# A change to a kernel

A Trainium2 kernel in raw Bass. Each change is traced through the code before it is run; then its result is given, and at the end why.

## The inputs

From the reference program:

~~~python
D_MODEL = 1024
BATCH = 1
SEQ = 256
DEPTH = 2
EPS = 1e-6
D_FF = 2816
CONV_WIDTH = 4
D_RG = D_MODEL // 2
RG_BLOCKS = 8
RG_C = 8.0
ML_HEADS = 4
D_ML = D_MODEL // 2
ML_HEAD_DIM = D_ML // ML_HEADS
ML_CHUNK = 128
D_AB_IN = 2 * D_RG + 4 * D_ML + 2 * ML_HEADS
NSA_HEADS = 16
NSA_GROUPS = 4
NSA_HEAD_DIM = 64
NSA_KV = NSA_GROUPS * NSA_HEAD_DIM
NSA_WIDTH = NSA_HEADS * NSA_HEAD_DIM
CMP_BLOCK = 32
CMP_STRIDE = 16
CMP_HIDDEN = 256
SEL_BLOCK = 64
SEL_TOPN = 8
WINDOW = 256
NSA_QBLOCK = 64
NSA_BRANCHES = 3
D_NSA_IN = NSA_WIDTH + 6 * NSA_KV + NSA_BRANCHES * NSA_HEADS
FORCED_SCORE = 1e6
N_EVEN = (DEPTH + 1) // 2
N_ODD = DEPTH // 2
PLE_DIM = 256
Q_BLOCK = 128
MLA_HEADS = 8
MLA_Q_LORA = 384
MLA_KV_LORA = 256
MLA_NOPE = 64
MLA_ROPE = 32
MLA_V = 64
MLA_QK = MLA_NOPE + MLA_ROPE
ROPE_THETA = 10000.0
GDN_HEADS = 4
GDN_DK = 128
GDN_DV = 128
GDN_CONV = 4
GDN_CHUNK = 64
GDN_KW = GDN_HEADS * GDN_DK
GDN_VW = GDN_HEADS * GDN_DV
GDN_CONV_CH = 2 * GDN_KW + GDN_VW
def setup_inputs(seed=0):
    out = dict(first_inputs(seed))
    for name, value in second_inputs(seed + 1).items():
        if name != "x":
            out[name + "_2"] = value
    return out
def setup_inputs(seed=0):
    import zlib
    import numpy as np
    out = dict(_drawn_inputs(seed))
    spreads = {}
    factors = {'rg_b_r': 8.0,
     'rg_b_i': 8.0,
     'ml_conv_b': 3.748,
     'ml_b_i': 200.0,
     'nsa_pe_k': 5.193,
     'nsa_k_b1': 8.0,
     'nsa_v_b1': 5.232,
     'nsa_b_gate': 2.873,
     'ln_ffn1_2': 3.174,
     'mla_q_a_norm_2': 8.0,
     'mla_kv_a_norm_2': 6.59,
     'mla_q_norm_2': 8.0,
     'mla_k_norm_2': 8.0,
     'gdn_out_norm_2': 10.957,
     'dsa_q_norm_2': 99.048,
     'dsa_k_norm_2': 31.201,
     'dsa_kidx_norm_2': 49.915,
     'ln_ffn2_2': 3.887,
     'ln_ple_2': 161.804}
    for name, (base, spread) in spreads.items():
        noise = np.random.default_rng([zlib.crc32(name.encode()), seed]).standard_normal(out[name].shape)
        drawn = base * np.exp(spread * noise) if base else spread * noise
        out[name] = jnp.asarray(drawn.astype(out[name].dtype))
    for name, factor in factors.items():
        out[name] = (out[name] * factor).astype(out[name].dtype)
    return out
~~~

## The kernel

This version passes the check below. Parts that the changes do not touch are left out, as marked.

~~~python
import numpy as np
import concourse.bass as bass
from concourse import mybir
from collections import namedtuple
from contextlib import ExitStack
F32 = mybir.dt.float32
I32 = mybir.dt.int32
R32 = mybir.dt.float32r
ALU = mybir.AluOpType
ACT = mybir.ActivationFunctionType
AX = mybir.AxisListType
MUL, ADD, SUB, MAX, MIN = ALU.mult, ALU.add, ALU.subtract, ALU.max, ALU.min
# ... lines 13 to 68 left out
    def wait_ge(self, *names):
        for name in names if self.e is not None else ():
            sem, val = self.b.at[name]
            if self.met.get(sem, 0) < val:
                self.met[sem] = val
                self.e.wait_ge(self.b.sem[sem], val)
# ... lines 75 to 79 left out
    def done(self, inst, inc, sem=None, by=1):
# ... lines 81 to 88 left out
class Vec(Lane):
    pool = False
    def tt(self, out, a, b, op, inc=None, back=1):
        self.hold(back)
        self.done(self.e and self.e.tensor_tensor(out, a, b, op), inc)
    def ts(self, out, a, s1, s2, op0, op1, inc=None, back=1):
# ... lines 95 to 99 left out
    def stt(self, out, a, s, b, op0, op1, inc=None, back=1):
        self.hold(back)
        self.done(self.e and self.e.scalar_tensor_tensor(out, a, s, b, op0, op1), inc)
    def cp(self, out, a, inc=None, back=1):
        self.hold(back)
        self.done(self.e and self.e.tensor_copy(out, a), inc)
    def rec(self, out, a, inc=None, back=1):
        self.hold(back)
        self.done(self.e and self.e.reciprocal(out, a), inc)
    def red(self, out, a, op, inc=None, back=1, negate=False):
        self.hold(back)
        self.done(self.e and self.e.tensor_reduce(out, a, AX.X, op, negate=negate), inc)
    def scan(self, out, a, b, init, op0, op1, inc=None, back=1):
        self.hold(back)
        self.done(self.e and self.e.tensor_tensor_scan(out, a, b, init, op0, op1), inc)
    def sumsq(self, junk, a, acc, inc=None, back=1):
# ... lines 116 to 118 left out
    def least(self, out, a, b, scale, acc, inc=None, back=1):
# ... lines 120 to 122 left out
    def set(self, out, v, inc=None, back=1):
        self.hold(back)
        self.done(self.e and self.e.memset(out, v), inc)
    def max8(self, out, a, inc=None, back=1):
        self.hold(back)
        self.done(self.e and self.e.max(out, a), inc)
    def strike(self, out, m, a, v, inc=None, back=1):
# ... lines 130 to 133 left out
    def rsqrt1(self, y, x, t, inc=None):
        self.tt(t, y, y, MUL)
        self.stt(t, t, 0.5, x, MUL, MUL)
        self.stt(y, t, 1.5, y, SUB, MUL, inc=inc)
    def rsqrt2(self, y, x, t, inc=None):
# ... lines 139 to 141 left out
        self.stt(y, t, 5.0, y, ADD, MUL, inc=inc)
    def rsqrt(self, y, x, t, inc=None):
# ... lines 144 to 146 left out
    def dma(self, dst, src, sem, inc=None):
        self.done(self.e and self.e.dma_start(dst, src), inc, sem, 16)
class Scal(Lane):
    def act(self, out, a, f, inc=None, back=1, **kw):
        self.hold(back)
        self.done(self.e and self.e.activation(out, a, f, **kw), inc)
    def dma(self, dst, src, sem, inc=None):
        self.done(self.e and self.e.dma_start(dst, src), inc, sem, 16)
class Mats(Lane):
    def mm(self, out, l, r, start, stop, inc=None):
# ... lines 157 to 159 left out
    def tr(self, out, a, ident, inc=None):
# ... lines 161 to 163 left out
    def mm3(self, out, lh, ll, rh, rl, start, stop, inc=None):
# ... lines 165 to 172 left out
        self.q, self.ends, self.before = list(range(len(self.aps))), [()] * len(self.aps), {}
# ... lines 174 to 176 left out
        self.before[use] = self.ends[k]
# ... lines 178 to 187 left out
def build(nc, wts, vecs, rows4, rowb, cons, rgw, xin, out):
    ctx = ExitStack()
    with ctx:
# ... lines 191 to 203 left out
        work = sb("work", [128, NW])
        ps = Banks([ctx.enter_context(nc.psum_tensor(f"ps{i}", [128, 512], F32))[:, :] for i in range(8)])
# ... lines 206 to 290 left out
        def hi(A, name, which=None):
# ... lines 292 to 299 left out
        def lo(E, name, which=None):
# ... lines 301 to 305 left out
        def hi_dve(V, name, part):
            wh, _, w = cut(name, part)
            V.wait_ge(loaded(name, part), gone(ahead(name, -2), part))
            V.cp(wh, w, inc=f"{name}:hi{part}")
# ... lines 310 to 357 left out
        def in_act(A, t, q, src, need, *free, back=1):
            A.wait_ge(need, *free)
            A.act(XH[:, 2 * q:2 * q + 2, :], src[:, 2 * q:2 * q + 2, :], ACT.Copy, inc=f"{t}.yh{q}", back=back)
        def in_dve(V, t, q, src, back=1):
# ... lines 362 to 364 left out
        def in2_act(A, t, half, src, need, *free):
            in_act(A, t, 2 * half, src, need, *free)
            in_act(A, t, 2 * half + 1, src, need, *free, back=2)
# ... lines 368 to 441 left out
            def act(A, between=None, early=None):
                def square(half, i):
                    A.wait_ge(f"{prev}.x{i}{half}")
                    A.act(SQ4[:, half, i, :], X[:, i, half * 512:half * 512 + 512], ACT.Square,
                          accum_out=n_s4[:, 2 * half + i:2 * half + i + 1], inc=(f"{t}.sq" if half else f"{t}.sqa") if i else None)
                flip_act(A, t, g, 0)
                if early:
                    early(A)
                square(0, 0)
                square(0, 1)
                if between:
                    between(A)
                square(1, 0)
                flip_act(A, t, g, 1)
                square(1, 1)
# ... lines 457 to 475 left out
            def act(A):
                norm.act(A)
                for n in range(2):
                    for i in range(2):
                        A.wait_ge(f"{t}.gx{i}{n}")
                        A.act(SQ4[:, n, i, :], quarter(n, i), ACT.Square, accum_out=n_s5[:, 2 * n + i:2 * n + i + 1],
                              inc=f"{t}.sq2" if n and i else None)
# ... lines 483 to 515 left out
        def row_dve(V, t, use=None):
            V.wait_ge(f"{t}.rb")
            V.cp(RB, ps[use or f"{t}.rb"][:, 0:256], inc=f"{t}.rbe")
        def softplus_dve(V, t, step, dst, x, t1, t2, t3, inc=None):
# ... lines 520 to 675 left out
            def act(A):
                if first:
                    wh, _, w = start_cut()
                    A.wait_ge(f"{t}.0:lda")
                    A.act(wh[:, :, 0:256], w[:, :, 0:256], ACT.Copy, inc=f"{t}.0:hia")
                    norm.act(A, early=start_act)
                else:
                    hi(A, f"{t}.0", (0, 1))
                    norm.act(A)
                hi(A, f"{t}.1", (1,) if after else (0, 1))
                for j in range(NFF):
                    nx2, b = ahead(f"{t}.{j}"), j % 2
                    if j >= NARROW:
                        A.wait_ge(f"{t}.{j}:g")
                        A.act(LW[:, b, 0:256], ps[f"{t}.g{j}"][:, 256:512], ACT.Copy, inc=f"{t}.gl{j}")
                    hi(A, nx2, (0,) if j else (0, 1))
                    A.wait_ge(f"{t}.gm{j}")
                    A.act(SG[:, b, :], GU[:, b, 0:256], ACT.Silu, inc=f"{t}.sg{j}")
                    if j < NFF - 1:
                        hi(A, f"{t}.{j}", (2,))
                    if j >= NARROW:
                        A.wait_ge(f"{t}.{j}:u")
                        A.act(LW[:, b, 256:512], ps[f"{t}.u{j}"][:, 256:512], ACT.Copy, inc=f"{t}.ul{j}")
                    if j < NFF - 1:
                        hi(A, nx2, (1,))
                    if j < NFF - 1:
                        A.wait_ge(f"{t}.h{j}")
                        if j >= 2:
                            A.wait_ge(f"{t}.{j - 2}:d")
                        A.act(HH[:, b, :], H[:, b, :], ACT.Copy, inc=f"{t}.hh{j}")
                    else:
                        split_last_act(A, 0)
                        for i in range(2):
                            A.wait_ge(f"{t}.h{j}{i}")
                            A.act(HH[:, 2, hs(i)], H[:, b, hs(i)], ACT.Copy, inc=f"{t}.hh{j}{i}")
                        split_last_act(A, 1)
                        hi(A, nx2, (1,))
                    if first:
                        params_act(A, j)
                    if t == "g1.0" and j in (6, 7):
                        A.wait_ge(f"{t}.nf")
                        A.act(X[:, j - 6, :], X[:, j - 6, :], ACT.Copy, scale=n_f[:, j - 6:j - 5], inc=f"{t}.xf{j}")
# ... lines 718 to 924 left out
        def ab_mixer(prev):
# ... lines 926 to 1154 left out
            def act(A):
# ... lines 1156 to 1229 left out
                in_act(A, t, 1, Y8, "ab.ya1", "ab_o.1")
# ... lines 1231 to 1259 left out
            def dve(V):
# ... lines 1261 to 1295 left out
                V.cp(NC, ps["ab.cl"][:, 0:8], inc="ab.nc")
# ... lines 1297 to 1310 left out
                V.cp(COL, ps["ab.col"][:, 0:16], inc="ab.col.e")
# ... lines 1312 to 1390 left out
        def nsa_mixer(prev):
# ... lines 1392 to 1407 left out
            OT = v3(buf(2048), 8)
# ... lines 1409 to 1412 left out
            NP = 16
# ... lines 1414 to 1444 left out
                    ps.give(use, f"nsa.pt{n}{e}")
            def result_pe(P, n):
                m, b = n // 2, n % 2
                a, bank = m // 4, f"nsa.O{m}"
                if not b:
                    ps.take(bank)
                    P.wait_ge("nsa.pct1", "nsa.vc.e1", "nsa_v.1.e0", "nsa_v.1.e1", *ps.free(bank))
                    P.mm(ps[bank][:, 0:256], VC[0:120, m * 128:m * 128 + 128], PCT[0:120, a, :], True, False)
                P.wait_ge(f"nsa.pt{n}0", f"nsa.pt{n}1")
                for kt in range(2):
                    for e in range(2):
                        v = VS[:, kt, b * 256 + (2 * a + e) * 64:b * 256 + (2 * a + e) * 64 + 64]
                        P.mm(ps[bank][64 * e:64 * e + 64, 128 * kt:256], v, PT[:, n % 2, e, 256 * kt:256 + 128 * kt], False,
                             b == 1 and kt == 1, inc=f"nsa.o{n}" if kt and e else None)
                if b:
                    ps.give(bank, f"nsa.ot{m}")
            def way_pe(P, q, n, i):
                hf, piece = q // 2, f"nsa_w{n}.{q // 2}"
                use = f"nsa.{'vw'[hf]}{n}{i}"
                if q % 2 == 0:
                    ps.take(use)
                    P.wait_ge(*ps.free(use))
                wh, wl = wide(piece)
                P.wait_ge(f"{piece}:lo{q % 2}", f"nsa.yl{q}")
                for j in (q % 2 * 2, q % 2 * 2 + 1):
                    kt, ws = hf * 4 + j, slice(j * 512, j * 512 + 512)
                    P.mm3(ps[use], XH[:, kt, hs(i)], XL[:, kt, hs(i)], wh[:, ws], wl[:, ws], j == 0, j == 3,
                          inc=(piece if i else f"{piece}:i0") if j == 3 else f"{piece}:a" if i and j == 1 else None)
                if q % 2:
                    ps.give(use, f"nsa.{('xe', 'x')[hf]}{i}{n}")
            def heads_pe(P):
                for n in range(NP + 3):
                    if n < NP:
                        scores_pe(P, n)
                    if n in (1, 2):
                        values_pe(P, 1, n - 1)
                    if 2 <= n < NP + 2:
                        turn_pe(P, n - 2)
                    if n >= 3:
                        result_pe(P, n - 3)
                    if n == 0:
                        values_pe(P, 0, 1)
                        ps.take("nsa.ct")
                        P.wait_ge("nsa.pc0", "nsa.pc1", *ps.free("nsa.ct"))
                        for i in range(2):
                            for a in range(2):
                                P.tr(ps["nsa.ct"][0:120, a * 256 + i * 128:a * 256 + i * 128 + 128], PC[:, i, a * 120:a * 120 + 120], IDN,
                                     inc="nsa.ct" if i and a else None)
                        ps.give("nsa.ct", "nsa.pct1")
                    if n in (9, 10):
                        way_pe(P, 0, 0, n - 9)
                    if n == 13:
                        way_pe(P, 1, 0, 0)
                        way_pe(P, 1, 0, 1)
                    if n in (14, 15):
                        way_pe(P, 0, 1, n - 14)
                        way_pe(P, 1, 1, n - 14)
                    if n in (17, 18):
                        way_pe(P, 2, n - 17, 0)
                        way_pe(P, 2, n - 17, 1)
                for n in range(2):
                    for i in range(2):
                        if n and i and t in follow:
                            follow[t].pe(P, 0)
                        way_pe(P, 3, n, i)
            def heads_act(A):
                for n in range(NP + 3):
                    if n < NP:
                        c = st[:, n % 3, :]
                    m = n - 2
                    for e in range(2):
                        if 0 <= m < NP:
                            A.wait_ge(f"nsa.t{m}{e}")
                            if m >= 2:
                                A.wait_ge(f"nsa.o{m - 2}")
                            A.act(PT[:, m % 2, e, :], ps[f"nsa.t{m}{e}"][:, 0:384], ACT.Copy, inc=f"nsa.pt{m}{e}", back=2)
                        if n < NP:
                            s = SM[:, n % 3, e, :]
                            A.wait_ge(f"nsa.mx{n}{e}")
                            for i in range(2):
# ... lines 1525 to 1534 stand in the diff
                    if n in (1, 2):
                        A.wait_ge("nsa_v.1" if n == 2 else "nsa_v.1:i0")
                        A.act(VS[:, n - 1, :], ps[f"nsa_v.1/{n - 1}"], ACT.Copy, scale=n_r[:, n - 1:n], inc=f"nsa_v.1.e{n - 1}")
                    if n in (8, 10):
                        hi(A, ahead("nsa_v.1"), (n // 2 - 4,))
                    for q, step in enumerate((7, 11, 15)):
                        if n == step:
                            in_act(A, t, q, OT, f"nsa.ot{2 * q + 1}")
                    if n in (14, 15):
                        hi(A, ahead("nsa_w0.0"), (n - 14,))
                    if n in (16, 17):
                        hi(A, ahead("nsa_w1.0"), (n - 16,))
            def heads_dve(V):
                for n in range(NP + 3):
                    m, c = n - 1, st[:, n % 3, :]
                    d = st[:, m % 3, 8:12]
                    def least(e, i):
                        k, o = 2 * e + i, slice(128 * i, 128 + 256 * i)
                        V.wait_ge(f"nsa.s{n}{e}")
                        if n >= 3 and not i:
                            V.wait_ge(f"nsa.t{n - 3}{e}")
                        V.least(SM[:, n % 3, e, o], ps[f"nsa.s{n}{e}"][:, o], CAUS[:, o], -0.125, c[:, k:k + 1],
                                inc=f"nsa.mx{n}{e}" if i else None, back=2)
                    def norm_(e):
                        for i in range(2):
                            s = SM[:, m % 3, e, 128 * i:128 + 256 * i]
                            V.ts(s, s, d[:, 2 * e + i:2 * e + i + 1], gates[:, m // 8 * 2 + e, i, m // 2 % 4, 1 + m % 2:2 + m % 2], MUL, MUL,
                                 inc=f"nsa.p{m}" if e and i else None, back=2 if n < NP or i else 1)
                    if n < NP:
                        least(0, 0)
                    if 0 <= m < NP:
                        V.wait_ge(f"nsa.ex{m}")
# ... lines 1567 to 1572 stand in the diff
                    if n < NP:
                        least(1, 1)
                    if 0 <= m < NP:
                        norm_(1)
                    if n == 0:
                        lo(V, ahead("nsa_v.0"))
                    if n in (9, 13):
                        lo(V, ahead("nsa_v.1"), (n // 4 - 2,))
                    for q, step in enumerate((8, 12, 16)):
                        if n == step:
                            in_dve(V, t, q, OT)
                    if n == 16:
                        lo(V, ahead("nsa_w0.0"), (0,))
                    for w, i, step in ((0, 0, 14), (0, 1, 14), (1, 0, 15), (1, 1, 16)):
                        if n == step:
                            xv = X[:, i, w * 512:w * 512 + 512]
                            V.wait_ge(f"nsa_w{w}.0" + ("" if i else ":i0"))
                            V.tt(xv, ps[f"nsa.v{w}{i}"], xv, ADD, inc=f"nsa.xe{i}{w}")
                    if n == 17:
                        lo(V, ahead("nsa_w0.0"))
                        lo(V, ahead("nsa_w1.0"))
            def compress_pe(P, r):
                use = "nsa.hh"
                if not r:
                    ps.take(use)
                    P.wait_ge("nsa.cg0", "nsa.cg1", *ps.free(use))
                P.wait_ge(f"nsa_vw1.{r}:ld")
                for i in range(4):
                    kt = r * 4 + i
                    for n in range(2):
                        w = raw(f"nsa_{'kv'[n]}w1.{r}")[:, i * 256:i * 256 + 256]
                        P.mm(ps[use][64 * n:64 * n + 64, 0:256], CG[:, n * 16 + kt, :], w, kt == 0, kt == 15,
                             inc=f"nsa_kw1.{r}" if n and i == 3 else None)
                if r == 3:
                    ps.give(use, "nsa.hh.e")
            def block_keys_pe(P):
                ps.take("nsa.kc")
                P.wait_ge("nsa_w2:ld", "nsa.hid", *ps.free("nsa.kc"))
                for e in range(2):
                    for m in range(2):
                        P.mm(ps["nsa.kc"][64 * e:64 * e + 64, 0:60], w4[:, 0, m, :], HID[:, m * 60:m * 60 + 60], m == 0, m == 1,
                             inc="nsa.kc" if e and m else None)
                ps.give("nsa.kc", "nsa.kc.e")
            def block_scores_pe(P, i):
                use = f"nsa.cs{i}"
                ps.take(use)
                P.wait_ge("nsa_q1.1.e", "nsa.kc.e", *ps.free(use))
                for q in range(8):
                    P.mm(ps[use][:, q * 30:q * 30 + 30], QT[:, q, hs(i)], KC[:, q // 4, :, :].rearrange("p e c -> p (e c)"), True, True,
                         inc=use if q == 7 else None)
                ps.give(use, f"{use}.e")
            def block_values_pe(P):
                ps.take("nsa.vc")
                P.wait_ge("nsa.hr", *ps.free("nsa.vc"))
                for a in range(2):
                    for m in range(2):
                        P.mm(ps["nsa.vc"][0:120, a * 64:a * 64 + 64], HR[:, m, a, :], w4[:, 1, m, :], m == 0, m == 1,
                             inc="nsa_w2" if a and m else None)
                ps.give("nsa.vc", "nsa.vc.e1")
            def hidden_pe(P):
                ps.take("nsa.ht")
                P.wait_ge("nsa.hh.e", *ps.free("nsa.ht"))
                for m in range(2):
                    P.tr(ps["nsa.ht"][:, hs(m)], HT[:, hs(m)], IDN, inc="nsa.ht" if m else None)
                ps.give("nsa.ht", "nsa.ht.e")
            def pe(P):
                cm_pe(P, "nsa_c0", t, norm)
                cm_pe(P, "nsa_c1", t, between=lambda P: row_pe(P, t))
                cm_pe(P, "nsa_q0.0", t)
                cm_pe(P, "nsa_q0.1", t)
                cm_pe(P, "nsa_q1.0", t, between=lambda P: compress_pe(P, 0))
                compress_pe(P, 1)
                tm_pe(P, "nsa_gt", v3(NG, 8), 8, 48, XF, "nsa_gt:ld", "nsa.xf")
                compress_pe(P, 2)
                cm_pe(P, "nsa_q1.1", t, between=lambda P: compress_pe(P, 3))
                hidden_pe(P)
                cm_pe(P, "nsa_k0.0", t)
                block_keys_pe(P)
                cm_pe(P, "nsa_k1.0", t, between=lambda P: block_scores_pe(P, 0))
                block_scores_pe(P, 1)
                block_values_pe(P)
                values_pe(P, 0, 0)
                heads_pe(P)
            def act(A):
                norm.act(A)
                for piece in ("nsa_c0", "nsa_c1", "nsa_q0.0", "nsa_q0.1"):
                    hi(A, ahead(piece))
                for i in range(2):
                    A.wait_ge(f"nsa_gt{i}.e")
                    A.act(GT[:, i, :], GT[:, i, :], ACT.Tanh, scale=0.5, inc=f"nsa.gt{i}")
                A.wait_ge("nsa_kw1.3")
                A.act(HT, ps["nsa.hh"][:, 0:256], ACT.Copy, inc="nsa.hh.e")
                hi(A, ahead("nsa_q1.0"))
                hi(A, ahead("nsa_q1.1"))
                A.wait_ge("nsa.g1")
                A.act(T1, T1, ACT.Tanh, scale=GELU, inc="nsa.g2")
                hi(A, ahead("nsa_k0.0"))
                for i in range(2):
                    A.wait_ge(f"nsa.cm{i}")
                    A.act(PC[:, i, :], PC[:, i, :], ACT.Exp, inc=f"nsa.ce{i}")
# ... lines 1673 to 1679 stand in the diff
                V.tt(dst, v3(ps[piece], 2), over(RB, 2, 256), MUL, inc=f"{piece}.e")
            def spread_dve(V, n):
                piece = f"nsa_c{n}"
                V.wait_ge(piece)
                b3 = v3(ps[piece], 2)
                for e in range(2):
                    r = slice(64 * e, 64 * e + 64)
                    V.tt(CK[n][0:64, e:4:2, :], b3[r, :, :], over(RB[r, :], 2, 256), MUL, back=1 + e)
                for e in range(2):
                    r = slice(64 * e, 64 * e + 64)
                    V.tt(CK[n][64:128, e:4:2, 0:255], b3[r, :, 1:256], over(RB[r, 1:256], 2, 255), MUL,
                         inc=f"{piece}.e" if e else None, back=3 + e)
            def gather_dve(V, n):
                pe_ = vec("nsa_pe_k") if n == 0 else vec("nsa_pe_v")
                for hf in range(2):
                    src = CK[n][:, :, 16 * hf:16 * hf + 240].rearrange("p g (c i two) -> p two i g c", i=8, two=2)[:, 0]
                    dst = CG[:, n * 16 + 8 * hf:n * 16 + 8 * hf + 8, 0:60].rearrange("p i (g c) -> p i g c", g=4)
                    pb = pe_[:, 8 * hf:8 * hf + 8].unsqueeze(2).unsqueeze(3).to_broadcast([128, 8, 4, 15])
                    V.tt(dst, src, pb, ADD, inc=f"nsa.cg{n}" if hf else None)
            def gelu_dve(V):
                V.wait_ge("nsa.ht")
                for n in range(2):
                    V.tt(v3(HID[:, n * 120:n * 120 + 120], 2), v3(ps["nsa.ht"][:, 0:256], 2)[:, :, n * 64:n * 64 + 60],
                         each(vec("nsa_v_b1") if n else vec("nsa_k_b1"), 2, 60), ADD, inc="nsa.ht.e" if n else None, back=1 + n)
                V.tt(T1, HID, HID, MUL)
                V.ts(T1, T1, 0.044715, 1.0, MUL, ADD)
                V.tt(T1, T1, HID, MUL, inc="nsa.g1")
            def hidden_dve(V):
                V.wait_ge("nsa.g2")
                V.stt(HID, T1, 1.0, HID, ADD, MUL)
                V.ts(HID[:, 0:120], HID[:, 0:120], 0.5, None, MUL, None, inc="nsa.hid")
                V.ts(HR.rearrange("p m a (r q) -> p (m a) r q", r=4),
                     v3(HID[:, 120:240], 4).unsqueeze(2).to_broadcast([128, 4, 4, 30]), 0.5, None, MUL, None, inc="nsa.hr", back=2)
            def dve(V):
                for q in range(1, 5):
                    norm.dve(V, q)
                    if q == 3:
                        lo(V, "nsa_c1", (0,))
                V.set(CG[:, :, 60:64], 0.0)
                lo(V, ahead("nsa_c0"))
                row_dve(V, t)
                spread_dve(V, 0)
                lo(V, ahead("nsa_c1"))
                gather_dve(V, 0)
                spread_dve(V, 1)
                lo(V, ahead("nsa_q0.0"))
                gather_dve(V, 1)
                scaled(V, "nsa_q0.0", QT[:, 0:2, :])
                V.set(KC, 0.0)
                V.red(BM, v3(IDN[:, 0:120], 8), ADD)
                scaled(V, "nsa_q0.1", QT[:, 2:4, :])
                lo(V, ahead("nsa_q0.1"))
                scaled(V, "nsa_q1.0", QT[:, 4:6, :])
                for i in range(2):
                    V.wait_ge(f"nsa_gt{i}")
                    V.stt(GT[:, i, :], ps[f"nsa_gt{i}"][:, 0:48], n_r[:, i:i + 1], row("nsa_b_gate"), MUL, ADD, inc=f"nsa_gt{i}.e")
                for i in range(2):
                    V.wait_ge(f"nsa.gt{i}")
                    V.ts(GT[:, i, :], GT[:, i, :], 1.0, 0.5, ADD, MUL)
                lo(V, ahead("nsa_q1.0"))
                gelu_dve(V)
                scaled(V, "nsa_q1.1", QT[:, 6:8, :])
                hidden_dve(V)
                lo(V, ahead("nsa_q1.1"), (0,))
                V.wait_ge("nsa.kc")
                kc = ps["nsa.kc"][:, 0:60].rearrange("p (a e c) -> p a e c", a=2, e=2)
                for e in range(2):
                    r = slice(64 * e, 64 * e + 64)
                    V.cp(KC[r, :, e, :], kc[r, :, e, :], inc="nsa.kc.e" if e else None, back=1 + e)
                lo(V, ahead("nsa_q1.1"), (1,))
                scaled(V, "nsa_k0.0", KS[0])
                lo(V, ahead("nsa_k0.0"))
                for i in range(2):
                    if i:
                        scaled(V, "nsa_k1.0", KS[1])
                    pc = v3(PC[:, i, :], 16)
                    V.wait_ge(f"nsa.cs{i}")
                    V.stt(pc, v3(ps[f"nsa.cs{i}"][:, 0:240], 16), 0.125, over(con("cmneg")[:, i * 15:i * 15 + 15], 16, 15), MUL, ADD,
                          inc=f"nsa.cs{i}.e")
                    V.red(mx, pc, MAX)
# ... lines 1760 to 1774 left out
                in_dve(V, t, 3, OT)
# ... lines 1776 to 1782 left out
        def even_mixer(prev):
# ... lines 1784 to 1832 left out
            for h in range(8):
                jobs.append(dict(q=lambda i, h=h: QT[0:96, h, hs(i)], k=KT[0:96, h, :], needs=(f"ev.qt1{h // 4}", f"ev.kt1{h // 4}"), vw=("ev.rq",),
                                 sc=lambda i, h=h: RQK[:, i * 8 + h:i * 8 + h + 1], mask=CAUS, gate=None,
                                 v=lambda kt, h=h: VT[:, kt, h, :], ow=(), bank=f"ev.O{h // 2}",
                                 rows=slice(64 * (h % 2), 64 * (h % 2) + 64), open=h % 2 == 0, pre=None, start=True, stop=True,
                                 fin=(OY[:, h // 2, :], f"ev.ot{h // 2}") if h % 2 else None))
# ... lines 1839 to 2168 left out
            def act(A):
# ... lines 2170 to 2254 left out
                in_act(A, t, 0, OY, "ev.ot3", "ev_z.1")
                in_act(A, t, 1, OY, "ev.ot3", back=2)
# ... lines 2257 to 2318 left out
            def reach_dve(V, i):
                q3, b = Q3[:, :, hs(i)], v3(ps[f"ev.e{i}"], 4)
                V.wait_ge(f"ev.e{i}")
                V.cp(v3(GL[i], 2), b[:, :, 63:128:64].rearrange("p h e -> p e h"))
# ... lines 2323 to 2350 left out
            def chunk_dve(V, n):
# ... lines 2352 to 2356 left out
                else:
                    V.cp(XX[i][r, :], T[i][r, :], inc="ev.vn0")
# ... lines 2359 to 2361 left out
                if n == 0:
                    V.wait_ge("ev.ks0")
                    V.cp(S_, ps["ev.ks0"], inc="ev.st0")
# ... lines 2365 to 2369 left out
            def dve(V):
# ... lines 2371 to 2410 left out
                V.cp(CE[:, 0:8], ps["ev.gc"][:, 0:8])
                V.stt(CE[:, 8:16], ps["ev.gc"][:, 8:16], 64.0, CE[:, 0:8], MUL, SUB, inc="ev.ce")
                V.wait_ge("ev.dr")
                V.cp(SR, ps["ev.dr"][0:8, 0:256], inc="ev.drc")
# ... lines 2415 to 2466 left out
                for i in range(2):
                    V.wait_ge(f"ev.uv{i}")
                    V.cp(T[i], ps[f"ev.uv{i}"], inc=f"ev.uu{i}")
# ... lines 2470 to 2522 left out
        def odd_mixer(prev):
# ... lines 2524 to 2530 left out
            OT = v3(buf(2048), 8)
# ... lines 2532 to 2539 left out
            for h in range(8):
                jobs.append(dict(q=lambda i, h=h: QT[:, h, i * 128:i * 128 + 128], k=KT[:, h // 4, :], needs=("od.kn", f"{TILES[h // 2]}.e"),
                                 vw=(), sc=lambda i, h=h: RN[:, i * 10 + h:i * 10 + h + 1], mask=MK, gate=None,
                                 v=lambda kt, h=h: VV[:, kt, h // 4 * 128:h // 4 * 128 + 128], ow=("od.ve0", "od.ve1"),
                                 bank=f"od.O{h}", rows=slice(0, 128), open=True, pre=None, start=True, stop=True,
                                 fin=(OT[:, h, :], f"od.ot{h}")))
# ... lines 2546 to 2646 left out
            def back_act(A, n):
# ... lines 2648 to 2650 left out
                if n in (5, 7, 9):
                    in_act(A, t, (n - 5) // 2, OT, f"od.ot{n - 4}")
# ... lines 2653 to 2656 left out
                if n == 11:
                    in_act(A, t, 3, OT, "od.ot7")
# ... lines 2659 to 2665 left out
            def act(A):
                A.wait_ge("od_kx:ld")
                A.act(WR, v3(raw("od_kx"), 8)[:, :, 64:72], ACT.Copy, inc="od_wi")
                norm.act(A)
                hi(A, ahead("od_ix.0"))
                A.wait_ge("od_ix.0")
                A.act(QI[:, 0:2, :], v3(ps["od_ix.0"], 2), ACT.Copy, inc="od_ix.0.e")
                A.wait_ge("od_kx")
                A.act(KX2[0:64, :], ps["od_kx"][0:64, 0:256], ACT.Square, inc="od.kx2")
                A.act(KX, ps["od_kx"][:, 0:256], ACT.Copy, inc="od.kxe", back=2)
                A.act(values_wide(WH)[:, :, 256:264], WR, ACT.Copy, inc="od_wi:hi", back=2)
                hi(A, ahead("od_kx"))
                A.wait_ge("od_ix.1")
                A.act(QI[:, 2:4, :], v3(ps["od_ix.1"], 2), ACT.Copy, inc="od_ix.1.e")
                hi(A, ahead("od_ix.1"))
                for i in range(2):
                    A.wait_ge("od_kv.1" if i else "od_kv.1:i0")
                    A.act(WI[:, i, :], ps[f"od.v{i}"][:, 256:264], ACT.Copy, inc=f"od.wi{i}", back=1 + i)
                    A.act(VV[:, i, :], ps[f"od.v{i}"][:, 0:256], ACT.Copy, scale=n_r[:, i:i + 1], inc=f"od.ve{i}", back=2)
                scores_act(A)
                hi(A, ahead("od_kv.1"))
                tiles_act(A, "od_kv.0", KT, SQ[:, 2048:2560])
                hi(A, ahead("od_kv.0"))
                for c in range(4):
                    piece = f"od_q{c // 2}.{c % 2}"
                    if c < 3:
                        hi(A, ahead(piece))
                    tiles_act(A, piece, QT[:, 2 * c:2 * c + 2, :], SQ[:, c * 512:c * 512 + 512])
                    if c == 0:
                        A.wait_ge("od.kn0")
                        for j in range(2):
                            for i in range(2):
                                A.act(DK[:, hs(2 * j + i)], IDN, ACT.Copy, scale=RN[:, i * 10 + 8 + j:i * 10 + 9 + j],
                                      inc="od.dk" if j and i else None, back=2 if i or j else 1)
                    if c == 2:
                        A.act(table, con("one1"), ACT.Exp)
                att_act(A, t, jobs, 4, SM, PT, st, back_act)
                last_act(A, t)
# ... lines 2704 to 2732 left out
            def back_dve(V, n):
                if 2 <= n <= 4:
                    norms_dve(V, "od.qt", "od_q1.1.s", 6, 8, -(128.0 ** -0.5), steps=(n - 2,))
                if n in (6, 8, 10):
                    in_dve(V, t, (n - 6) // 2, OT)
# ... lines 2738 to 2743 left out
                if n == 11:
                    in_dve(V, t, 3, OT)
# ... lines 2746 to 2813 left out
            def act(A):
                norm.act(A)
                for n in range(2):
                    hi(A, ahead(gate(n)[0]))
                    if n == 0:
                        hi(A, ahead(gate(n)[1]))
                    for i in range(2):
                        last = gate(n)[1]
                        A.wait_ge(last if i else f"{last}:i0", f"{t}.nh")
                        A.act(TH[:, n, i, :], ps[f"{last}/{i}"], ACT.Tanh, scale=n_h[:, i:i + 1], inc=f"{last}.e{i}")
# ... lines 2824 to 3112 left out
~~~

## The check

Each version is built for the chip and then run in the instruction-level simulator with its race detector on. The run must end, and the outputs must be finite and agree with the reference within bounds. A version can fail by a data race, a semaphore race, a deadlock, NaN or inf, wrong values, a read of memory that it has not written, or a refusal by the build. The simulator fills memory that was never written with NaN and refuses most reads of bytes that still belong to an earlier tile. The race detector takes semaphore waits and drains, with what follows from them, as order. Queue order serves between TensorE's matmuls and transposes, except in the row-tile case below; on another engine it does not order a compute instruction's write after an earlier compute instruction's read, whatever the distance. It also counts as data races, when nothing orders them, two engines on one PSUM bank and 32-partition quadrant, reads included; two matmuls from different row tiles of one tiling mode into one bank and quadrant; and two Pool instructions in which different Q7 cores both read or both write the same 16 partitions, the cores being counted from each operand's start partition. A wait on an engine's compute instruction covers its earlier compute instructions. Most reads of SBUF or PSUM bytes last written under another tensor's name are refused, padding included.

## Change 1, to the kernel above

~~~diff
--- before.py
+++ after.py
@@ -1525,10 +1525,9 @@
                                 k, o = 2 * e + i, slice(128 * i, 128 + 256 * i)
                                 A.act(s[:, o], s[:, o], ACT.Exp, scale=-1.0, bias=c[:, k:k + 1], accum_out=c[:, 4 + k:5 + k],
                                       inc=f"nsa.ex{n}" if e and i else None, back=2)
-                    m = n - 3
-                    if m >= 0 and m % 2:
-                        A.wait_ge(f"nsa.o{m}")
-                        A.act(OT[:, m // 2, :], ps[f"nsa.O{m // 2}"][:, 0:256], ACT.Copy, inc=f"nsa.ot{m // 2}", back=2)
+                    if n == NP + 2:
+                        A.wait_ge(f"nsa.o{NP - 1}")
+                        A.act(OT[:, 7, :], ps["nsa.O7"][:, 0:256], ACT.Copy, inc="nsa.ot7", back=2)
                     if n == 0:
                         A.wait_ge("nsa.ct")
                         A.act(PCT[0:120, :, :], v3(ps["nsa.ct"][0:120, :], 2), ACT.Copy, inc="nsa.pct1")
@@ -1567,6 +1566,10 @@
                         V.rec(d, st[:, m % 3, 4:8], back=2 if n < NP else 1)
                     if n < NP:
                         least(0, 1)
+                    if n >= 5 and n % 2:
+                        V.wait_ge(f"nsa.o{n - 4}")
+                        V.cp(OT[:, (n - 5) // 2, :], ps[f"nsa.O{(n - 5) // 2}"][:, 0:256], inc=f"nsa.ot{(n - 5) // 2}", back=2)
+                    if n < NP:
                         least(1, 0)
                     if 0 <= m < NP:
                         norm_(0)
@@ -1673,7 +1676,7 @@
                 hi(A, ahead("nsa_k1.0"))
                 hi(A, ahead("nsa_v.0"))
                 heads_act(A)
-                in_act(A, t, 3, OT, "nsa.ot7")
+                in_act(A, t, 3, OT, "nsa.ot7", "nsa.ot6")
                 last_act(A, t)
             def scaled(V, piece, dst):
                 V.wait_ge(piece)
~~~

### Trace

1. Hunks in order.
- heads_act: the Act copy of every `nsa.O{m}` to `OT[:, m, :]` at even n from 4 goes. Only m = 7 stays, at n = NP + 2 = 18, after `nsa.o15`.
- heads_dve: at odd n from 5 to 17 a new `V.cp(OT[:, (n - 5) // 2, :], ...)` sits between `least(0, 1)` and `least(1, 0)`, with its own `if n < NP` after it. It incs `nsa.ot0` to `nsa.ot6`.
- act: the last in_act gains the wait `nsa.ot6`.

2. Indices. n = 5: waits `nsa.o1`, reads O0, writes slot 0. n = 11: `nsa.o7`, O3, slot 3. n = 17: `nsa.o13`, O6, slot 6. In result_pe, head pair m ends with `nsa.o{2m+1}` on its last matmul (b, kt, e all 1), so o1 to O0, o7 to O3 and o13 to O6 match. n = 18 is even, so Vector stops there, and Act does slot 7 after `nsa.o15`. All eight names have exactly one producer.

3. Operands. The source is 256 fp32 columns of a PSUM bank, the destination a 256-column slice of OT. Vector already copies PSUM to SBUF elsewhere (`V.cp(COL, ps["ab.col"][:, 0:16]...)`), and the Trainium skill's PSUM page lets VectorE read PSUM at any dtype. One PSUM input only, so the single-input rule is kept. A copy alters no value against ACT.Copy.

4. Does Vector wait at n = 5 for something PE cannot yet do? PE issues `result_pe(P, n - 3)` last among the heads work, so o1 belongs to PE trip 4, while `least(0, 0)` and `least(0, 1)` have already waited for `nsa.s50` of PE trip 5. o1 therefore precedes s50 on PE. At n = 17 no least runs; o13 is in PE trip 16, which needs `nsa.pt130/1` (Act trip 15) and turn_pe(14), fed by `nsa.p14` from Vector trip 15. Nothing there depends on Vector 17.

5. The release has moved later: `ps.give(bank, f"nsa.ot{m}")` now means the bank is free only after Vector trip 2m + 5, which itself needs s{2m+5}. Could PE need that bank for the very scores Vector is waiting for? take and scores_pe are left out; the queue list `self.q` suggests first-in first-out, used here only as a plausible model, with two score and two turn banks a trip.
- Plain trips: O{m} goes back at the end of PE trip 2m + 4 and stands last of eight. Trip 2m + 5 takes s, s, t, t and the next O (five). Trip 2m + 6 reaches the old bank as its third take. It waits for Vector 2m + 5, which needs only PE trips up to 2m + 5.
- Trips 9 and 10 hold two banks for way_pe. O2, released after trip 8, is last of eight; trip 9 takes six, so trip 10 takes it as its second score bank and waits for ot2 at Vector 9. That needs s9 and o5, both earlier.
- O3, given in trip 10: v01 leaves six queued with O3 last; trip 11 takes five, and O3 is s0 of trip 12, waiting for Vector 11. O4, given in trip 12, is last of six; trip 13 takes five; it is s0 of trip 14, waiting for Vector 13.
- O5, given in trip 14, is first taken in trip 16 after the ways' takes, waiting for Vector 15. O6, given in trip 16, is taken after the ways, waiting for Vector 17, whose need is PE 16.
No cycle arises under that model, and the smallest gap is one trip.

6. The moved reads of OT on Act: steps 7, 11, 15 wait for ot1, ot3, ot5. These now come from Vector trips 7, 11, 15. At n = 7, Vector's copy needs s7, t4, `nsa.ex6` and o3. Act has issued its ex7 and pt5 work before in_act in trip 7, so Vector does not need anything behind Act's wait. At 15, s15 may need banks released by `nsa.xe00`, `nsa.xe01` in Vector 14, which wait for PE 13; o11 is in PE 14. Again all earlier. in_dve at 8, 12, 16 comes one Vector trip later and depends on that Act copy.

7. Does one wait cover both slots? in_act q reads slots 2q and 2q + 1. For q = 0, ot1 is a Vector instruction after ot0, and a wait on an engine's compute instruction covers its earlier compute instructions. For q = 3 the slots are split: slot 7 by Act, slot 6 by Vector. `in_act(A, t, 3, OT, "nsa.ot7", "nsa.ot6")` passes ot6 through `*free` to `A.wait_ge(need, *free)`, which closes it. The Act-to-Act read of slot 7 has the ot7 wait and back=1.

8. Vector's own reads of OT: in_dve's body is left out. Its purpose needs yh from Act, and that follows an Act wait for the odd ot. Even without that, other Vector instructions lie between the copy at n = 7 and the read at n = 8, so any hold of back=1 or 2 covers it.

9. Waits lost on Act: o1, o3, ..., o13. PT reuse keeps `A.wait_ge(f"nsa.o{m - 2}")`. Overwriting XH at step 7 after PE's earlier reads is ordered by ot1, which follows Vector's wait on o3, and also by the o3 wait for pt5 in the same trip. hi pieces use their own load and gone waits. The name m is no longer rebound, but later lines of the trip use only n.

10. Neighbours on Vector: holds count backwards. `norm_(0)` with back=2 needs rec. Before: rec, least01, least10, norm. After: rec, least01, cp, least10, norm; back=2 reaches cp, behind which rec lies. An inserted instruction only lengthens distances, so earlier producers stay covered. least(1, 0) touches SM and `c`, unrelated to cp. The cp itself reads PE data and writes a slot with no nearby Vector access, so back=2 suffices.

11. Bank conflict: during cp, O{m}'s bank is off PE until its next taker waits on ot{m}; no Act read of it remains for m below 7. For m = 7 Act alone reads. First write to OT by Vector: the buffer's earlier tenants are not printed; cp follows o1, which stands behind PE's values, turns and Act's PT, so earlier work on all engines is largely ordered.

12. Weighing: no fault is found. The riskiest access is in_act q = 3 reading slot 6 from Vector, closed by the added `"nsa.ot6"`; next is the later bank release, which leaves a trip to spare on the modelled queue. A pass is forecast, with residual risk in the unseen bank queue and OT's earlier tenants.

Verdict before the run: it passes the check (chance of passing: 88 in 100).

### Result

The version passed the check. It also gave the right result on a Trainium2 chip.

## Why change 1 passed

A near version failed with a data race:

~~~text
RaceCondition: Single-core race (core 0)
READ(work) without proper synchronization with prior op WRITE(work) which is DVE instruction #1130, but this READ is only synchronized with DVE instructions through #1129.
Prior Instruction I-21672 : DVE TensorCopy wait:S[matmul_done]>=411 out=[dt.float32@work_set+14044:[[20000, 128], [1, 256]]] in=[dt.float32@ps0_set:[[512, 128], [1, 256]]]  update:S[vector_done]++1
Current Instruction I-15797 : ACT Activation wait:S[scalar_done]>=769 out=[dt.float32r@XBt_set+3072:[[4096, 128], [512, 2], [1, 256]]] in=[dt.float32@work_set+14044:[[20000, 128], [1, 512]], 0, 1, 0] func=ActivationFunctionType.Copy  update:S[scalar_done]++1
~~~

From that version to this one:

~~~diff
--- before.py
+++ after.py
@@ -1677,5 +1677,5 @@
                 hi(A, ahead("nsa_v.0"))
                 heads_act(A)
-                in_act(A, t, 3, OT, "nsa.ot7")
+                in_act(A, t, 3, OT, "nsa.ot7", "nsa.ot6")
                 last_act(A, t)
             def scaled(V, piece, dst):
~~~

The riskiest place is right after `heads_act(A)` in `act`. `in_act(A, t, 3, OT, ...)` reads `src[:, 2 * q:2 * q + 2, :]`, slots 6 and 7. After the change those slots come from two engines: Vector's `V.cp(OT[:, (n - 5) // 2, :], ...)` at n = 17 writes slot 6, and Act writes slot 7 after `nsa.o15`. A wait on `nsa.ot7` orders Act's own copy but not Vector's copy of slot 6. The added `"nsa.ot6"` enters `*free` and so `A.wait_ge(need, *free)`, which orders the Vector write.

The near version lacked just that argument. Its message shows an ACT Copy reading 512 elements of `work` at 14044 while waiting on `scalar_done`. The unordered prior is a DVE TensorCopy of 256 elements from `ps0` to the same start: slot 6, the first half of the read. Act was ordered with DVE only through #1129, and the copy is #1130. The deciding rule is the check's: waits and drains, with what follows from them, make order.

For q = 0 to 2 both slots come from Vector, odd after even, so `nsa.ot{2 * q + 1}` covers both. In the kernel before the change Act wrote all eight slots, so `nsa.ot7` sufficed. The later bank release, through `ps.give(bank, f"nsa.ot{m}")`, caused no deadlock.

The trace in hindsight. Step 7 decided it: it split q = 3 into slot 7 by Act and slot 6 by Vector, and found the wait on `nsa.ot6` that the near version lacks. Step 6 has one false name: the releases in Vector 14 are `nsa.xe00` and `nsa.xe10`, since the line incs `nsa.xe{i}{w}` and step 14 has w = 0 for both; `nsa.xe01` comes in Vector 15, after PE 14. Its conclusion stands with the right name. In step 5 the need of s{2m+5} holds only up to m = 5, since no least runs at n = 17, as step 4 says.

Step 5 rests on a guessed first-in first-out bank queue and on the left-out `scores_pe`; the pass settles that no deadlock arose, not that the model is right. Step 8 rests on the left-out body of `in_dve`, step 10 on the left-out `hold`, and step 11 leaves OT's earlier tenants open. The clean run shows no race there in this version. The chip run gave the right result too.

To carry over. When the writes of a buffer move to another engine but one slot stays behind, check each later read that spans both kinds of slot: it must be ordered after each writer by waits or drains, with what follows from them, since a wait on the reader's own engine does not by itself order the other's write.
